# A change to a kernel

A Trainium2 kernel in raw Bass. Each change is traced through the code before it is run; then its result is given, and at the end why.

## The inputs

From the reference program:

~~~python
D_MODEL = 1024
BATCH = 1
SEQ = 128
DEPTH = 1
DEC_BATCH = 1
DEC_SEQ = 512
PAST_LEN = 256
GRID_W = 64
D_ATTN = D_MODEL // 2
HEAD_DIM = 64
N_HEADS_A = D_ATTN // HEAD_DIM
WIN_ROWS = 8
WIN_COLS = 16
D_POOL = D_MODEL // 4
POOL_WINDOWS = (2, 4, 8, 16)
POOL_GROUP_DIM = D_POOL // len(POOL_WINDOWS)
D_CONV = D_MODEL // 4
CONV_WIDTH = 31
D_MIX = D_ATTN + D_POOL + D_CONV
D_IN = 3 * D_ATTN + D_POOL + 2 * D_CONV
N_EXPERTS = 16
N_GROUPS = 4
EXPERTS_PER_GROUP = N_EXPERTS // N_GROUPS
TOP_K = 2
D_FF = 512
EPS = 1e-6
kernel_name = "hybrid_natten_pool_conformer_moe_diffusion_step"
_drawn_inputs = setup_inputs
def setup_inputs(seed: int = 0) -> dict:
    key = jax.random.key(seed)
    ks = jax.random.split(key, 32)
    def nrm(k, shape, s):
        return jax.random.normal(k, shape, jnp.float32) * s
    return {
        "x_prompt": nrm(ks[0], (BATCH, SEQ, D_MODEL), 1.0),
        "x_sample": nrm(ks[1], (DEC_BATCH, DEC_SEQ, D_MODEL), 1.0),
        "cache_k": nrm(ks[2], (DEC_BATCH, DEPTH, PAST_LEN, N_HEADS_A, HEAD_DIM), 1.0),
        "cache_v": nrm(ks[3], (DEC_BATCH, DEPTH, PAST_LEN, N_HEADS_A, HEAD_DIM), 1.0),
        "c": nrm(ks[4], (DEC_BATCH, D_MODEL), 1.0),
        "c_ctx": nrm(ks[5], (D_MODEL,), 1.0),
        "w_ada": nrm(ks[6], (DEPTH, D_MODEL, 6 * D_MODEL), 0.5 * D_MODEL ** -0.5),
        "b_ada": nrm(ks[7], (DEPTH, 6 * D_MODEL), 0.02),
        "norm1_g": 1.0 + nrm(ks[8], (DEPTH, D_MODEL), 0.1),
        "norm2_g": 1.0 + nrm(ks[9], (DEPTH, D_MODEL), 0.1),
        "w_in": nrm(ks[10], (DEPTH, D_MODEL, D_IN), D_MODEL ** -0.5),
        "w_out": nrm(ks[11], (DEPTH, D_MIX, D_MODEL), D_MIX ** -0.5),
        "rpb": nrm(ks[12], (DEPTH, N_HEADS_A, 2 * WIN_ROWS - 1, 2 * WIN_COLS - 1), 0.1),
        "pool_w": nrm(ks[13], (DEPTH, len(POOL_WINDOWS), POOL_GROUP_DIM, POOL_GROUP_DIM), POOL_GROUP_DIM ** -0.5),
        "pool_scale": 1.0 + nrm(ks[14], (DEPTH, D_POOL), 0.1),
        "conv_w": nrm(ks[15], (DEPTH, CONV_WIDTH, D_CONV), CONV_WIDTH ** -0.5),
        "conv_b": nrm(ks[16], (DEPTH, D_CONV), 0.02),
        "conv_ln_g": 1.0 + nrm(ks[17], (DEPTH, D_CONV), 0.1),
        "conv_ln_b": nrm(ks[18], (DEPTH, D_CONV), 0.02),
        "conv_pw_w": nrm(ks[19], (DEPTH, D_CONV, D_CONV), D_CONV ** -0.5),
        "conv_pw_b": nrm(ks[20], (DEPTH, D_CONV), 0.02),
        "w_router": nrm(ks[21], (D_MODEL, N_EXPERTS), D_MODEL ** -0.5),
        "b_router": nrm(ks[22], (N_EXPERTS,), 0.01),
        "moe_w_gate": nrm(ks[23], (DEPTH, N_EXPERTS, D_MODEL, D_FF), D_MODEL ** -0.5),
        "moe_w_up": nrm(ks[24], (DEPTH, N_EXPERTS, D_MODEL, D_FF), D_MODEL ** -0.5),
        "moe_w_down": nrm(ks[25], (DEPTH, N_EXPERTS, D_FF, D_MODEL), D_FF ** -0.5),
        "final_g": 1.0 + nrm(ks[26], (D_MODEL,), 0.1),
    }
def setup_inputs(seed=0):
    import zlib
    import numpy as np
    out = dict(_drawn_inputs(seed))
    spreads = {}
    factors = {'cache_k': 3.01,
     'rpb': 8.0,
     'pool_scale': 2.688,
     'conv_b': 6.061,
     'conv_ln_g': 2.879,
     'conv_ln_b': 6.258,
     'conv_pw_b': 8.0}
    for name, (base, spread) in spreads.items():
        noise = np.random.default_rng([zlib.crc32(name.encode()), seed]).standard_normal(out[name].shape)
        drawn = base * np.exp(spread * noise) if base else spread * noise
        out[name] = __import__('jax').numpy.asarray(drawn.astype(out[name].dtype))
    for name, factor in factors.items():
        out[name] = (out[name] * factor).astype(out[name].dtype)
    return out
~~~

## The kernel

This version passes the check below. Parts that the changes do not touch are left out, as marked.

~~~python
from contextlib import ExitStack
import numpy as np
import concourse.bass as bass
from concourse import mybir
from concourse.alu_op_type import AluOpType as ALU
ACT = mybir.ActivationFunctionType
F32 = mybir.dt.float32
U32 = mybir.dt.uint32
I32 = mybir.dt.int32
AX = mybir.AxisListType
P = 128
D = 1024
# ... lines 13 to 16 left out
TT = NTOK // P
ROWS, COLS = 8, 64
G, GC = 8, 8
H, DH = 8, 64
DA = H * DH
# ... lines 22 to 49 left out
CW = [("ident", P), ("tri", P), ("ones", P), ("iota", P), ("tok", TT), ("tie", 16),
      ("edge", 32), ("invw", 2), ("cols2", 2), ("mask", 3 * 256), ("thr", 8)]
# ... lines 52 to 66 left out
    _o += _w
NCW = _o
def shape_constants():
    c = np.zeros((P, CWID), np.float32)
    def put(name, v):
        c[:, CO[name][0]:CO[name][1]] = v
    p = np.arange(P)
    put("ident", np.eye(P))
    put("tri", p[:, None] < p[None, :])
    put("ones", 1.0)
    put("iota", p[None, :])
    put("tok", p[:, None] + P * np.arange(TT)[None, :])
    put("tie", (np.arange(4)[None, :] < np.arange(4)[:, None]).reshape(1, 16))
    e = np.ones((P, 2, 2, 8))
    w_of = np.array([[2, 4], [8, 16]])
    for ch in range(2):
        for half in range(2):
            w = w_of[ch, half]
            for i in range(8):
                e[64 * half:64 * half + 64, ch, 0, i] = w / min(w, i + w // 2)
                e[64 * half:64 * half + 64, ch, 1, i] = w / min(w, 8 - i + w // 2)
    put("edge", e.reshape(P, 32))
# ... lines 89 to 97 stand in the diff
        kcol = (2 * t - 1 + gk) * 8 + kc
        cs = np.clip(qcol - WC // 2, 0, COLS - WC)
        ok = (kcol[None] >= cs[:, None]) & (kcol[None] < cs[:, None] + WC) & (kcol[None] >= 0) & (kcol[None] < COLS)
        m[:, v] = np.where(ok, 0.0, NEG)
    put("mask", m.reshape(P, 768))
    return c
def fill_plan():
    plan = [(("vec",), "D")]
    plan += [(("xT", i, h), "AD"[h]) for i in range(TT) for h in range(2)]
    for j in (0, 2):
        plan += [(("ada", j), "A"), (("adT", j), "A")]
    plan += [(("cw",), "D")]
    for j in (1, 3):
        plan += [(("ada", j), "A"), (("adT", j), "A")]
    plan += [(("pa", m), "A") for m in range(4)] + [(("pac",), "A"), (("ada", 4), "A")]
    plan += [(("g", m), "A") for m in range(2)] + [(("gc",), "A"), (("adT", 4), "A"), (("ada", 5), "A")]
    plan += [(("q", m), "A") for m in range(4)] + [(("qc",), "A"), (("adT", 5), "A"), (("ada", 6), "A")]
    plan += [(("ck", i), "A") for i in range(2)]
    plan += [(("k", m), "A") for m in range(4)] + [(("kc",), "A"), (("adT", 6), "A"), (("ada", 7), "A")]
    plan += [(("mu",), "D"), (("muc",), "D")]
    plan += [(("v", m), "A") for m in range(2)] + [(("var",), "D"), (("varc",), "D")]
    plan += [(("v", m), "A") for m in range(2, 4)] + [(("vc",), "A"), (("adT", 7), "A"), (("ada", 8), "A")]
# ... lines 120 to 142 left out
PAIRS = 4 * H
# ... lines 144 to 152 left out
LAST = {3: ("pac",), 4: ("gc",), 0: ("qc",), 1: ("kc",), 2: ("vc",)}
# ... lines 154 to 163 left out
def build(nc, t):
# ... lines 165 to 187 left out
    ss = sb("ss", [P, 3, TT])
# ... lines 189 to 193 left out
    def K(name):
        return cst[:, CO[name][0]:CO[name][1]]
    def V(name):
        return (vecT if name in dict(VR) else cwT)[:, VO[name][0]:VO[name][0] + VO[name][1]]
    ident = K("ident")
    hT = ra[:, :].rearrange("p (k n) -> p k n", k=KD)
    bc = ra[:, 0:4096].rearrange("p (b n) -> p b n", b=4)
    cuts, o = [], 0
    for n in (4 * NTOK, 4 * 640, 4 * PAST, 4 * NCTX, 4 * 520, 520, 2 * 520, 512, H * 256, 1024, 2048, 1024):
        cuts.append(rb[:, o:o + n])
        o += n
    assert o <= 16984
    qT, kT, kcT, kpT = (v.rearrange("p (m n) -> p m n", m=4) for v in cuts[0:4])
    vl = cuts[4].rearrange("p (j h e) -> p j h e", j=4, h=H)
    vp = cuts[5].rearrange("p (h e) -> p h e", h=H)
    vc = cuts[6].rearrange("p (j h e) -> p j h e", j=2, h=H)
    at = cuts[7]
    raw = cuts[8].rearrange("p (h r w) -> p h r w", h=H, r=8)
    bm = cuts[9].rearrange("p (b n) -> p b n", b=4)
    pr = cuts[10].rearrange("p (b n) -> p b n", b=4)
    pts = cuts[11].rearrange("p (b n) -> p b n", b=2)
    hT0 = cuts[9].rearrange("p (k n) -> p k n", k=KD)
    ckr = cuts[10][:, 0:1024].rearrange("p (j n) -> p j n", j=2)
# ... lines 217 to 221 left out
    before = rb[:, 13568 + 10 * NT:13568 + 10 * NT + (TT + 1) * NE]
# ... lines 223 to 228 left out
    yc = re[:, 0:e0].rearrange("p (m n) -> p m n", m=2)
    sg = re[:, e0:e1].rearrange("p (m n) -> p m n", m=2)
    acc = re[:, e1:e2].rearrange("p (m n) -> p m n", m=2)
    df = re[:, e2:e3].rearrange("p (m n) -> p m n", m=2)
    rs = re[:, 0:NTOK]
    mrow = re[0:64, 5312:5440]
    vrow, cwrow, rprow = re[:, 5000:5128], re[:, 5128:5256], re[:, 5256:5304]
    h2T = re[:, 0:5120].rearrange("p (k n) -> p k n", k=KD)
    xg = rc[:, 0:2048].rearrange("p (b n) -> p b n", b=2)
    xt = rc[:, 2048:4096].rearrange("p (b k n) -> p b k n", b=2, k=KD)
    hid = rc[:, 4096:5120].rearrange("p (b n) -> p b n", b=2)
    yo = re[:, 0:2048].rearrange("p (b n) -> p b n", b=2)
    gs = re[:, 2048:3072].rearrange("p (b n) -> p b n", b=2)
    hidT = re[:, 3072:4096].rearrange("p (b n) -> p b n", b=2)
    wset = [[slots[:, s, :] for s in EVEN], [odd[:, q, :] for q in range(3)]]
    fy = slots[:, :, :].rearrange("p a b -> p (a b)")[:, 0:2 * TT * D].rearrange("p (c k n) -> p c k n", c=TT, k=2)
    pa_, pb_ = ra[:, 4096:4416], ra[:, 4416:4736]
    rw = re[:, 5120:5440]
    S = {n: sem(n) for n in """cst_in vec_in cw_in small_in poolw_in cachek_in cachev_in rpb_in rpad_out rwin_out raw_in bc_in bc2_in
        psum_full evac_a evac_d cond_zero cond_ready ssq_ready ms_ready sqrt_ready xn_ready mod_ready h_ready h0_ready
        pads_ready rpad_ready ones_ready tap_done df_ready sq_ready sd_ready yn_ready
# ... lines 250 to 256 stand in the diff
    x_in = [sem(f"x_in{i}") for i in range(TT)]
    h2_out = [sem(f"h2_out{i}") for i in range(2)]
    xg_in = [sem(f"xg_in{i}") for i in range(2)]
    y_out = [sem(f"y_out{i}") for i in range(2)]
    fy_in = [sem(f"fy_in{i}") for i in range(TT)]
    def chained(eng, name):
        n = [0]
        def link(ins):
            n[0] += 1
            ins.then_inc(S[name], 1)
            eng.wait_ge(S[name], n[0])
        return link
    def filled(eng, *key):
        eng.wait_ge(S["psum_full"], NTH[key] + 1)
        return bank[BANK[key]]
# ... lines 272 to 280 stand in the diff
    def over_tiles(eng, body, over_body=None):
        for n in range(NE):
            body(n // 2, n % 2)
        eng.wait_ge(S["oi_ready"], 1)
        more = eng.value_load(oi[0:1, 0:1], min_val=0, max_val=MAXOV)
        for b in range(2):
            with eng.If(more > b):
                (over_body or body)(NE // 2, b)
        with eng.If(more > 2):
            with eng.Fori(NE // 2 + 1, NE // 2 + MAXOV // 2) as i:
                for b in range(2):
                    with eng.If(more > i * 2 + (b - NE)):
                        (over_body or body)(i, b)
                eng.nop()
    def turn(i, b):
        return 2 * i + b if isinstance(i, int) else NE
    def place(n):
        return VISIT[n] if n < NE else n
    def cap(n):
        return CAP[VISIT[n]] if n < NE else P
    def pieces(n):
        return {P: 1, 96: 6, 64: 2}[cap(n)]
    def stored(b, n):
        return 16 * sum(pieces(m) for m in range(b, min(n, NE), 2))
    def y_stored(i, b):
        if isinstance(i, int):
            return stored(b, 2 * i + b) + 16 * max(0, i - NE // 2)
        return i * 16 + (stored(b, NE) - 16 * (NE // 2))
    block = ctx.enter_context(nc.Block())
    @block.sync
    def _(sp):
        sp.dma_start(cst[:, :], t["consts"]).then_inc(S["cst_in"], 16)
# ... lines 313 to 321 stand in the diff
                sp.dma_start(pww[:, :, :], t["conv_pw_w"][0].rearrange("(k p) n -> p k n", p=P)).then_inc(S["small_in"], 16)
                sp.dma_start(wr[:, :, :], t["w_router"].rearrange("(k p) n -> p k n", p=P)).then_inc(S["small_in"], 16)
                sp.dma_start(br[:, :], t["b_router"].rearrange("(a n) -> a n", a=1).to_broadcast([P, NE])).then_inc(S["small_in"], 16)
            if n == 7:
                sp.dma_start(ckr[:, :, :], t["cache_k"][0, 0].rearrange("(j p) h e -> p j (h e)", p=P)).then_inc(S["cachek_in"], 16)
                for j in range(2):
                    sp.dma_start(vc[:, j, :, 0:DH], t["cache_v"][0, 0, j * P:(j + 1) * P]).then_inc(S["cachev_in"], 16)
            if BEFORE[n] is not None:
                sp.wait_ge(S["psum_full"], NTH[LOADS[BEFORE[n]][1]] + 1)
            kind, j = key
            if kind == "ada":
                src = t["w_ada"][0].rearrange("(k p) n -> p k n", p=P)[:, :, 512 * j:512 * j + 512]
            elif kind == "in":
                src = t["w_in"][0].rearrange("(k p) n -> p k n", p=P)[:, :, 512 * j:min(512 * j + 512, 2304)]
            else:
                src = t["w_out"][0].rearrange("(k p) n -> p k n", p=P)[:, 4 * j:4 * j + 4, :]
            if n == 9:
                sp.wait_ge(S["zeros_ready"], 1)
                for q in range(NE, BIG):
                    sp.dma_start(t["yd"][q * P:(q + 1) * P, :], cuts[11]).then_inc(S["zeros_out"], 16)
                for q in range(NE):
                    if CAP[q] < P:
                        sp.dma_start(t["yd"][q * P + CAP[q]:(q + 1) * P, :], cuts[11][0:P - CAP[q], :]).then_inc(S["zeros_out"], 16)
# ... lines 345 to 395 left out
            sp.wait_ge(S["gu_full"], tile * 2 + 2)
            load(b, 1, e)
            sp.wait_ge(S["y_full"], tile * 2 + 2)
            load(b, 2, e)
        for b in range(2):
            with sp.If(more > b):
                load_more(b, NE - 2 + b, b)
            store(b, NE - 2 + b)
        def over_pair(i):
            for b in range(2):
                with sp.If(more > i * 2 + (2 + b)):
                    load_more(b, i * 2 + (NE + b), i * 2 + (2 + b))
                with sp.If(more > i * 2 + b):
                    store(b, i * 2 + (NE + b))
                    sp.wait_ge(y_out[b], i * 16 + (stored(b, NE) + 16))
                    sp.sem_inc(S["over_stored"], 1)
        over_pair(0)
        with sp.If(more > 2):
            with sp.Fori(1, MAXOV // 2) as i:
                over_pair(i)
                sp.nop()
        for b in range(2):
# ... lines 418 to 434 stand in the diff
        sc = nc.scalar
        def evac(out, in_, func=ACT.Copy, last=True, **kw):
            ins = sc.activation(out, in_, func, **kw)
            if last:
                ins.then_inc(S["evac_a"], 1)
        o = 0
        for name, rows in VR:
            src = t[name]
            if len(src.shape) == 2:
                src = src[0]
            act.dma_start(vrow[o:o + rows, :], src.rearrange("(a p) -> a p", p=P)).then_inc(S["vec_in"], 16)
            o += rows
        emptied(act, "vec")
        act.wait_ge(S["cond_zero"], 1)
        sc.activation(cond[:, :, 0], V("c_ctx"), ACT.Silu)
        sc.activation(cond[:, :, 1], V("c"), ACT.Silu).then_inc(S["cond_ready"], 1)
        def ada(j):
            if j:
                filled(act, "adT", {2: 0, 1: 2, 3: 1}.get(j, j - 1))
            b = filled(act, "ada", j)
            evac(adr[:, :], b[:, 0:P])
        def adT(j):
            b = filled(act, "adT", j)
# ... lines 458 to 464 stand in the diff
        ins.then_inc(S["ssq_ready"], 1)
        act.wait_ge(S["ms_ready"], 1)
        sc.activation(ss[:, 1, :], ss[:, 0, :], ACT.Sqrt).then_inc(S["sqrt_ready"], 1)
        for i in range(TT):
            b = filled(act, "xT", i, 0)
            evac(hT[:, 0:4, i * P:(i + 1) * P], b[:, :].rearrange("p (k n) -> p k n", k=4))
        for j in (0, 2, 1, 3):
            ada(j)
            adT(j)
        act.wait_ge(S["pads_ready"], 2)
        for m in range(4):
            b = filled(act, "pa", m)
            dst = up[:, m, PADP:PADP + NLAT] if m < 2 else yc[:, m - 2, HALO:HALO + NLAT]
            evac(group(dst), ungroup(b[:, :]))
        b = filled(act, "pac")
        four = b[:, :].rearrange("p (m n) -> p m n", m=4)
        evac(up[:, :, CTXP + PADP:CTXP + PADP + NCTX], four[:, 0:2], last=False)
        evac(yc[:, :, CTXC + HALO:CTXC + HALO + NCTX], four[:, 2:4])
        ada(4)
        for m in range(2):
            b = filled(act, "g", m)
# ... lines 486 to 490 left out
        for m in range(4):
            b = filled(act, "q", m)
            evac(qT[:, m, 0:NLAT], b[:, :], scale=DH ** -0.5)
        b = filled(act, "qc")
        evac(qT[:, :, NLAT:NTOK], b[:, :].rearrange("p (m n) -> p m n", m=4), scale=DH ** -0.5)
# ... lines 496 to 506 left out
        b = filled(act, "kc")
# ... lines 508 to 511 left out
        def swish():
            act.wait_ge(S["yn_ready"], 1)
            for m in range(2):
                for dst, src in ((sg[:, m, 0:NLAT], acc[:, m, 0:NLAT]),
                                 (sg[:, m, NLAT:NTOK], acc[:, m, CTXC:CTXC + NCTX])):
                    ins = sc.activation(dst, src, ACT.Silu, scale=V("conv_ln_g")[:, m:m + 1], bias=V("conv_ln_b")[:, m:m + 1])
            ins.then_inc(S["act_ready"], 1)
        emptied(act, "muc")
        sc.activation(sg[:, :, 0:NLAT], acc[:, :, 0:NLAT], ACT.Square)
        sc.activation(sg[:, :, NLAT:NTOK], acc[:, :, CTXC:CTXC + NCTX], ACT.Square).then_inc(S["sq_ready"], 1)
        for j in range(4):
            b = filled(act, "v", j)
            evac(vl[:, j, :, 0:DH], b[:, :].rearrange("p (h e) -> p h e", h=H))
            if j == 2:
                emptied(act, "varc")
                sc.activation(rs, rs, ACT.Sqrt).then_inc(S["sd_ready"], 1)
        swish()
        b = filled(act, "vc")
        evac(vp[:, :, 0:DH], b[:, :].rearrange("p (h e) -> p h e", h=H))
# ... lines 531 to 534 left out
        for m in range(2):
            b = filled(act, "pl", m)
            evac(ungroup(mT[:, 4 + m, 0:NLAT]), group(b[:, :]), ACT.Identity, scale=V("pool_scale")[:, m:m + 1])
        b = filled(act, "plc")
        for m in range(2):
            evac(mT[:, 4 + m, NLAT:NTOK], b[:, m * P:(m + 1) * P], ACT.Identity, last=m == 1,
                 scale=V("pool_scale")[:, m:m + 1])
# ... lines 542 to 558 left out
        for i in range(STEPS):
            for u in (i, i + 1) if i < PAIRS and i % 2 == 0 else ():
# ... lines 561 to 563 left out
                sc.activation(pr[:, u % 4, 0:256], pr[:, u % 4, 0:256], ACT.Exp, bias=nmx)
# ... lines 565 to 573 left out
            if i > PAIRS and BESIDE.get(i - 1, "-")[0] == "Sc":
                j = BESIDE[i - 1][1]
                emptied(act, "Sc", j)
                sc.activation(pr[:, j, :], pr[:, j, :], ACT.Exp).then_inc(S["expc_done"], 1)
# ... lines 578 to 583 left out
        def rms2(i):
# ... lines 585 to 587 left out
            sc.activation(junk2, x[:, i, :], ACT.Square, accum_out=ss[:, 0, i:i + 1]).then_inc(S["ssq2_ready"], 1)
            act.wait_ge(S["ms2_ready"], i + 1)
            sc.activation(ss[:, 1, i:i + 1], ss[:, 0, i:i + 1], ACT.Sqrt).then_inc(S["sqrt2_ready"], 1)
# ... lines 591 to 596 left out
        for i in range(1, TT + LAG):
# ... lines 598 to 601 left out
            if i >= LAG:
                c = i - LAG
                if c == TT - LAG:
                    emptied(act, "lg", c - 1)
                    sc.activation(rw[:, 0:c * NE], rw[:, 0:c * NE], ACT.Sigmoid).then_inc(S["aff_ready"], 1)
                b = filled(act, "lg", c)
                evac(rw[:, c * NE:(c + 1) * NE], b[:, 0:NE], ACT.Copy if c < TT - LAG else ACT.Sigmoid)
        def xt_out(i, b):
# ... lines 610 to 612 left out
            sc.activation(xt[:, b, 0:4, 0:c], bank[0][:, :].rearrange("p (k n) -> p k n", k=4)[:, :, 0:c],
                          ACT.Copy).then_inc(S["xt_evac_a"], 1)
        def tiles(i, b):
# ... lines 616 to 618 left out
            w = 512 if c == P else 4 * c
            sc.activation(gs[:, b, 0:w], bank[2][:, 0:w], ACT.Silu).then_inc(S["silu_done"], 1)
            xt_out(i + b, 1 - b)
            act.wait_ge(S["hidT_full"], i * 4 + (2 * b + 1))
            ge(act, "y_full", i * 4 + (2 * b - 2))
            w = 128 if c == 64 else 256
            sc.activation(hidT[:, b, 0:w], bank[6][:, 0:w], ACT.Copy).then_inc(S["hidT_evac_a"], 1)
            act.wait_ge(S["y_full"], i * 4 + (2 * b + 1))
            ge(act, y_out[b], y_stored(i, b))
            w = 256 if c == 64 else 512
            sc.activation(yo[:, b, 0:w], bank[4][:, 0:w], ACT.Copy).then_inc(S["y_evac_a"], 1)
        xt_out(0, 0)
        over_tiles(act, tiles)
        def gate(c):
            act.wait_ge(fy_in[c], 32)
            sc.activation(fy[:, c, 0, :], fy[:, c, 0, :], ACT.Copy, scale=wts[:, 0, c:c + 1]).then_inc(S["first_ready"], 1)
        gate(0)
        gate(1)
        for d in range(TT):
            act.wait_ge(S["x2_ready"], d + 1)
            sc.activation(fy[:, d, 1, :], x[:, d, :], ACT.Square, accum_out=ss[:, 0, d:d + 1]).then_inc(S["ssq3_ready"], 1)
            if d + 2 < TT:
# ... lines 641 to 649 stand in the diff
        v = nc.vector
        def evac(out, in_):
            v.tensor_copy(out, in_).then_inc(S["evac_d"], 1)
        b = filled(dve, "vec")
        evac(vecT[:, :], b[:, 0:NVEC])
        dve.wait_ge(S["ssq_ready"], 1)
        v.tensor_scalar(ss[:, 0, :], ss[:, 0, :], 1.0 / D, EPS, ALU.mult, ALU.add).then_inc(S["ms_ready"], 1)
        dve.wait_ge(S["sqrt_ready"], 1)
        link(v.reciprocal(ss[:, 2, :], ss[:, 1, :]))
        for i in range(TT):
            if i >= 2:
                filled(dve, "xT", i - 2, 1)
            v.tensor_scalar(xn[:, i % 2, :], x[:, i, :], ss[:, 2, i:i + 1], None, ALU.mult).then_inc(S["xn_ready"], 1)
            if i >= 1:
                b = filled(dve, "xT", i - 1, 1)
                evac(hT[:, 4:8, (i - 1) * P:i * P], b[:, :].rearrange("p (k n) -> p k n", k=4))
        b = filled(dve, "xT", TT - 1, 1)
        evac(hT[:, 4:8, (TT - 1) * P:TT * P], b[:, :].rearrange("p (k n) -> p k n", k=4))
        b = filled(dve, "cw")
        evac(cwT[:, :], b[:, 0:NCW])
        emptied(dve, "xT", TT - 1, 0)
        emptied(dve, "xT", TT - 1, 1)
# ... lines 672 to 697 left out
        for key, a, w in (("var", 0, NLAT), ("varc", NLAT, NCTX)):
# ... lines 699 to 706 left out
        def norm(u):
# ... lines 708 to 718 left out
            v.tensor_tensor(dst, ob[:, :, 0:DH],
                            rw[:, 4 * u:4 * u + 4].unsqueeze(2).to_broadcast([P, 4, DH]), ALU.mult).then_inc(S["o_free"], 1)
        def prompt_scores(j):
# ... lines 722 to 725 left out
            v.tensor_tensor(pr[:, j, :].rearrange("p (h n) -> p h n", h=4), four,
                            st[:, 0, 4 * j:4 * j + 4].unsqueeze(2).to_broadcast([P, 4, P]),
                            ALU.subtract).then_inc(S["evac_d"], 1)
        def add_mixed(i, hf):
# ... lines 730 to 733 left out
            link(v.tensor_tensor(b[:, :], b[:, :], bc[:, 0 if i < 4 else 1, cols], ALU.mult))
            v.tensor_tensor(x[:, i, cols], x[:, i, cols], b[:, :], ALU.add).then_inc(S["evac_d"], 1)
        beside = {"Sc": prompt_scores, "wo": add_mixed}
        for i in range(STEPS):
            if i < PAIRS:
# ... lines 739 to 743 left out
                link(v.tensor_tensor_reduce(pr[:, i % 4, 0:256], b[:, 0:256], bm[:, i % 4, :], 1.0, st[:, 0, i:i + 1],
# ... lines 745 to 750 left out
        for i in range(TT):
# ... lines 752 to 758 left out
            v.tensor_scalar(ss[:, 0, i:i + 1], ss[:, 0, i:i + 1], 1.0 / D, EPS, ALU.mult, ALU.add).then_inc(S["ms2_ready"], 1)
            dve.wait_ge(S["sqrt2_ready"], i + 1)
            link(v.reciprocal(ss[:, 2, i:i + 1], ss[:, 1, i:i + 1]))
# ... lines 762 to 768 left out
            ins = v.scalar_tensor_tensor(h2[:, i % 2, :], x[:, i, :], ss[:, 2, i:i + 1],
                                         bc[:, 2, :] if i < 4 else bc2[:, 0, :], ALU.mult, ALU.mult)
# ... lines 771 to 785 left out
        def beats(values, groups, out):
            w = 16 * groups
            mine = values.rearrange("p (g e) -> p g e", g=groups).unsqueeze(3).to_broadcast([P, groups, 4, 4])
            other = values.rearrange("p (g e) -> p g e", g=groups).unsqueeze(2).to_broadcast([P, groups, 4, 4])
# ... lines 790 to 792 left out
            tie = K("tie").unsqueeze(1).to_broadcast([P, groups, 16])
# ... lines 794 to 800 left out
        link(v.tensor_tensor(sel[:, 0:early].rearrange("p (i e) -> p i e", i=TT - 1),
                             aff[:, 0:early].rearrange("p (i e) -> p i e", i=TT - 1),
                             br[:, :].unsqueeze(1).to_broadcast([P, TT - 1, NE]), ALU.add))
# ... lines 804 to 811 left out
        in_g = ing.unsqueeze(2).to_broadcast([P, TT * NG, EPG])
# ... lines 813 to 825 left out
        def pick(dst, vals):
            w = two.rearrange("p (k i e) -> p k i e", k=2, i=TT)
            link(v.tensor_tensor(w, hot.rearrange("p k (i e) -> p k i e", i=TT),
                                 vals.unsqueeze(1).to_broadcast([P, 2, TT, NE]), ALU.mult))
# ... lines 830 to 834 left out
        link(v.tensor_tensor(no_later, K("iota")[:, 0:NE].unsqueeze(1).to_broadcast([P, NE, NE]),
                             K("iota")[:, 0:NE].unsqueeze(2).to_broadcast([P, NE, NE]), ALU.is_le))
# ... lines 837 to 848 left out
        link(v.tensor_copy(base[:, 0:2], K("iota")[:, 0:2]))
        link(v.scalar_tensor_tensor(key, rows, float(NE), K("iota")[:, 0:NE], ALU.mult, ALU.subtract))
        link(v.tensor_tensor(pairs, key[:, 2:NE].unsqueeze(1).to_broadcast([P, 14, 14]),
                             key[:, 2:NE].unsqueeze(2).to_broadcast([P, 14, 14]), ALU.is_gt))
# ... lines 853 to 861 left out
        link(v.tensor_tensor(over5, excess.unsqueeze(2).to_broadcast([P, NE, 5]),
                             K("thr")[:, 0:5].unsqueeze(1).to_broadcast([P, NE, 5]), ALU.is_gt))
        link(v.tensor_reduce(nov, over5, AX.X, ALU.add))
        sums = room[:, 336:592].rearrange("p (e f) -> p e f", f=NE)
        link(v.tensor_tensor(sums, nov.unsqueeze(1).to_broadcast([P, NE, NE]),
# ... lines 867 to 871 left out
        link(v.tensor_tensor(hits, hot.rearrange("p k (i e) -> p (k i) e", e=NE).unsqueeze(1).to_broadcast([P, 3, 2 * TT, NE]),
                             tab.unsqueeze(2).to_broadcast([P, 3, 2 * TT, NE]), ALU.mult))
# ... lines 874 to 878 left out
        link(v.tensor_tensor(over4, ov.rearrange("p k i -> p (k i)").unsqueeze(2).to_broadcast([P, 2 * TT, 4]),
                             K("thr")[:, 1:5].unsqueeze(1).to_broadcast([P, 2 * TT, 4]), ALU.is_ge))
# ... lines 881 to 892 left out
        link(v.tensor_tensor(th, K("iota")[:, 0:NT].unsqueeze(1).unsqueeze(1).to_broadcast([P, 2, TT, NT]),
                             til.unsqueeze(3).to_broadcast([P, 2, TT, NT]), ALU.is_equal))
        v.tensor_tensor(th, th, K("tok").unsqueeze(1).unsqueeze(3).to_broadcast([P, 2, TT, NT]),
                        ALU.mult).then_inc(S["tiles_hot"], 1)
        for k in range(2):
            v.tensor_tensor(rowhot[:, k * TT:(k + 1) * TT, :], K("iota").unsqueeze(1).to_broadcast([P, TT, P]),
                            row[:, k].unsqueeze(2).to_broadcast([P, TT, P]), ALU.is_equal).then_inc(S["rows_hot"], 1)
# ... lines 900 to 904 left out
        jj = K("iota")[:, 0:MAXOV].unsqueeze(2).to_broadcast([P, MAXOV, NE])
        def row16(ap):
            return ap.unsqueeze(1).to_broadcast([P, MAXOV, NE])
# ... lines 908 to 911 left out
        link(v.tensor_tensor(tv, tv, row16(K("iota")[:, 0:NE]), ALU.mult))
        link(v.tensor_reduce(names[:, 1:1 + MAXOV], tv, AX.X, ALU.add))
        link(v.tensor_tensor(pairs, K("iota")[:, 2:NE].unsqueeze(2).to_broadcast([P, 14, 14]),
                             base[:, 2:NE].unsqueeze(1).to_broadcast([P, 14, 14]), ALU.is_equal))
        link(v.tensor_tensor(pairs, pairs, K("iota")[:, 2:NE].unsqueeze(1).to_broadcast([P, 14, 14]), ALU.mult))
# ... lines 917 to 933 left out
            c = cap(turn(i, b))
            dve.wait_ge(S["silu_done"], i * 2 + (b + 1))
            dve.wait_ge(S["gu_full"], i * 4 + (2 * b + 2))
            ge(dve, "hidT_full", i * 4 + (2 * b - 2))
            for cols in {P: (slice(0, 256), slice(256, 512)), 96: (slice(0, 256), slice(256, 384)),
                         64: (slice(0, 128), slice(128, 256))}[c]:
                v.tensor_tensor(hid[:, b, cols], gs[:, b, cols], bank[3][:, cols], ALU.mult).then_inc(S["hid_done"], 1)
            dve.wait_ge(S["hidT_full"], i * 4 + (2 * b + 2))
            ge(dve, "y_full", i * 4 + (2 * b - 2))
            a, w = {P: (256, 256), 96: (256, 128), 64: (128, 128)}[c]
            v.tensor_copy(hidT[:, b, a:a + w], bank[7][:, 0:w]).then_inc(S["hidT_evac_d"], 1)
            xt_out(i + b, 1 - b)
            dve.wait_ge(S["y_full"], i * 4 + (2 * b + 2))
            ge(dve, y_out[b], y_stored(i, b))
            a, w = (256, 256) if c == 64 else (512, 256 if c == 96 else 512)
            v.tensor_copy(yo[:, b, a:a + w], bank[5][:, 0:w]).then_inc(S["y_evac_d"], 1)
        xt_out(0, 0)
        over_tiles(dve, tiles)
        def mean_square(c):
            dve.wait_ge(S["ssq3_ready"], c + 1)
            v.tensor_scalar(ss[:, 0, c:c + 1], ss[:, 0, c:c + 1], 1.0 / D, EPS, ALU.mult, ALU.add).then_inc(S["ms3_ready"], 1)
# ... lines 955 to 960 stand in the diff
            link(v.scalar_tensor_tensor(fy[:, c, 0, :], fy[:, c, 1, :], wts[:, 1, c:c + 1], fy[:, c, 0, :],
                                        ALU.mult, ALU.add))
            if c >= 1:
                mean_square(c - 1)
            link(v.tensor_tensor(fy[:, c, 0, :], fy[:, c, 0, :], bc[:, 0 if c < 4 else 1, :], ALU.mult))
# ... lines 966 to 983 stand in the diff
            if len(src.shape) == 2:
                src = src[0]
            o = VO[name][0]
            pool.dma_start(cwrow[o:o + rows, :], src.rearrange("(a p) -> a p", p=P)).then_inc(S["cw_in"], 16)
        g.memset(poolw[:, :, :], 0.0).then_inc(S["rpad_ready"], 1)
        g.memset(vl[:, :, :, DH:DH + 1], 1.0)
        g.memset(vc[:, :, :, DH:DH + 1], 1.0)
        g.memset(vp[:, :, DH:DH + 1], 1.0).then_inc(S["ones_ready"], 1)
        g.memset(rc[:, 0:2 * LP], 0.0).then_inc(S["pads_ready"], 1)
        g.memset(cuts[11], 0.0).then_inc(S["zeros_ready"], 1)
        pool.wait_ge(S["rpad_ready"], 1)
        for q in range(4):
            a, m = 64 * (q % 2), q // 2
            pool.dma_start(poolw[a:a + 64, m, a:a + 64], t["pool_w"][0, q]).then_inc(S["poolw_in"], 16)
        pool.wait_ge(S["rpb_in"], 16)
        pool.dma_start(t["rpad"], rprow[0:120, :]).then_inc(S["rpad_out"], 16)
        filled(pool, "xT", TT - 1, 1)
        g.memset(re[:, 0:e0], 0.0).then_inc(S["pads_ready"], 1)
        def modulation(vec, a=0, n=KD):
            emptied(pool, "adT", 2 * vec + (a + n) // 4 - 1)
            m = mod[:, vec, :, a:a + n]
            def both(rows):
                return rows.unsqueeze(1).to_broadcast([P, 2, n])
            ins = g.tensor_tensor(m, m, both(V("b_ada")[:, 8 * vec + a:8 * vec + a + n]), ALU.add)
            if vec in (1, 4):
                link(ins)
                link(g.tensor_scalar(m, m, 1.0, None, ALU.add))
                ins = g.tensor_tensor(m, m, both(V("norm1_g" if vec == 1 else "norm2_g")[:, a:a + n]), ALU.mult)
            ins.then_inc(S["mod_ready"], 1)
        pool.wait_ge(S["evac_d"], 1)
        for a in (0, 4):
            modulation(0, a, 4)
            modulation(1, a, 4)
        pool.wait_ge(S["h_ready"], KD)
        g.tensor_copy(hT0[:, :, 0:64], hT[:, :, NLAT - 64:NLAT])
# ... lines 1019 to 1032 stand in the diff
            p = slice(64 * half, 64 * half + 64)
            for a, b, w in seg:
                link(g.tensor_scalar(df[p, m, b:b + w], src[p, m, a:a + w], K("invw")[p, m:m + 1], None, ALU.mult))
        pool.wait_ge(S["cst_in"], 16)
        link(g.tensor_tensor(s1[:, :, 1:LP], up[:, :, 0:LP - 1], up[:, :, 1:LP], ALU.add))
        mean(s1, 0, 0)
        link(g.tensor_tensor(s2[:, :, 2:LP - 1], s1[:, :, 1:LP - 2], s1[:, :, 3:LP], ALU.add))
        mean(s2, 0, 1)
        link(g.tensor_tensor(s1[:, :, 4:LP - 3], s2[:, :, 2:LP - 5], s2[:, :, 6:LP - 1], ALU.add))
        mean(s1, 1, 0)
        link(g.tensor_tensor(s2[:, :, 8:LP - 7], s1[:, :, 4:LP - 11], s1[:, :, 12:LP - 3], ALU.add))
        mean(s2, 1, 1)
        edge = K("edge").rearrange("p (m s n) -> p m s n", m=2, s=2)
        for a, b, w in seg:
            link(g.tensor_tensor(df[:, :, b:b + 8], df[:, :, b:b + 8], edge[:, :, 0, :], ALU.mult))
            link(g.tensor_tensor(df[:, :, b + w - 8:b + w], df[:, :, b + w - 8:b + w], edge[:, :, 1, :], ALU.mult))
            ins = g.tensor_tensor(df[:, :, b:b + w], df[:, :, b:b + w], up[:, :, a:a + w], ALU.subtract)
        ins.then_inc(S["df_ready"], 1)
        modulation(2)
        modulation(3)
        emptied(pool, "vc")
        pool.dma_start(t["new_v"][0, 0], vp[:, :, 0:DH]).then_inc(S["vcache_out"], 16)
        emptied(pool, "ko")
        pool.dma_start(t["new_k"][0, 0].rearrange("n h e -> n (h e)"), at).then_inc(S["kcache_out"], 16)
        def row(vec, who):
            r = (2 * vec + who) * KD
            return t["modr"][r:r + KD, :].rearrange("a b -> (a b)").unsqueeze(0).to_broadcast([P, D])
        pool.wait_ge(S["raw_in"], 16 * 16)
        for s in range(PAIRS):
            if s >= 4:
# ... lines 1063 to 1071 stand in the diff
            if s == 16:
                modulation(5)
            if s == 22:
                emptied(pool, "modT")
                pool.dma_start(t["modr"], mrow).then_inc(S["mrow_out"], 16)
            if s == 25:
                pool.wait_ge(S["mrow_out"], 16)
                for q, (vec, who) in enumerate(((0, 1), (0, 0), (2, 1), (1, 1))):
                    pool.dma_start(bc[:, q, :], row(vec, who)).then_inc(S["bc_in"], 16)
        emptied(pool, "aT", 4)
        for q, vec in enumerate((2, 1)):
            pool.dma_start(bc2[:, q, :], row(vec, 0)).then_inc(S["bc2_in"], 16)
        for i in range(TT):
            if i < TT - 1:
                pool.wait_ge(S["hn_ready"], i + 1)
                g.tensor_tensor(h2[:, i % 2, :], h2[:, i % 2, :], bc[:, 3, :], ALU.add).then_inc(S["h2_ready"], 1)
                pool.wait_ge(S["h2_ready"], i + 1)
            else:
                pool.wait_ge(S["h2_last"], 1)
            pool.dma_start(t["h2d"][i * P:(i + 1) * P, :], h2[:, i % 2, :]).then_inc(h2_out[i % 2], 16)
        for q, src in enumerate((row(3, 1), row(3, 0), t["final_g"].rearrange("(a n) -> a n", a=1).to_broadcast([P, D]))):
            pool.dma_start(bc[:, q, :], src).then_inc(S["bcend_in"], 16)
# ... lines 1094 to 1098 left out
            if isinstance(tile, int):
                c, at_n = cap(tile), slice(place(tile), place(tile) + 1)
            g.tensor_copy(gi[:, b:b + 1], ridx[:, at_n]).then_inc(S["gi_ready"], 1)
            pool.wait_ge(S["gi_ready"], tile + 1)
            pool.sem_inc(S["gi_seen"], 1)
            g.indirect_dma_start(xg[0:c, b, :], None, t["h2d"],
                                 bass.IndirectOffsetOnAxis(ap=gi[0:c, b:b + 1], axis=0)).then_inc(xg_in[b], 16)
        gather(0, 0)
        gather(1, 1)
        def tiles(i, b):
            pool.wait_ge(S["xt_full"], i * 4 + (2 * b + 2))
            gather(b, i * 2 + (2 + b))
        def overflow(i, b):
            tiles(i, b)
            pool.wait_ge(xg_in[b], i * 16 + 32)
            pool.sem_inc(S["xg_seen"], 1)
        over_tiles(pool, tiles, overflow)
        for b in range(2):
            pool.wait_ge(xg_in[b], 16 * (NE // 2 + 1))
        pool.wait_ge(S["moe_stored"], 1)
        for c in range(TT):
# ... lines 1120 to 1129 stand in the diff
        mm = nc.tensor.matmul
        def take(*key):
            n = NTH[key]
            if key in ASIDE:
                if key[1] == 3:
                    emptied(pe, key[0], 1)
            elif n >= RING:
                emptied(pe, *PLAN[n - RING][0])
            return bank[BANK[key]]
        def give(ins):
            ins.then_inc(S["psum_full"], 1)
        def slot(*key):
            n = LOADNO[key]
            pe.wait_ge(w_slot[SLOT[n]], 16 * SLOT[:n + 1].count(SLOT[n]))
            return slots[:, SLOT[n], :]
        def transposes(key, tiles):
            b = take(*key)
            for q, ap in enumerate(tiles):
                ins = nc.tensor.transpose(b[:, q * P:(q + 1) * P], ap, ident)
            give(ins)
        pe.wait_ge(S["vec_in"], 16 * len(VR))
        pe.wait_ge(S["cst_in"], 16)
# ... lines 1152 to 1218 left out
        project(0, "q", "qc")
# ... lines 1220 to 1224 left out
        project(1, "k", "kc")
        adT(6)
        ada(7)
        def channel_sums(key, pieces):
            b = take(key)
            for m, ap in enumerate(pieces):
                ins = mm(b[:, 0:ap.shape[1]], K("ones"), ap, start=m == 0, stop=m == 1)
# ... lines 1232 to 1237 left out
        for j in range(5):
# ... lines 1239 to 1243 left out
            if j == 1:
                pe.wait_ge(S["sq_ready"], 1)
                channel_sums("var", [sg[:, m, 0:NLAT] for m in range(2)])
# ... lines 1247 to 1305 left out
        for i in range(STEPS):
            if i < PAIRS and i % 2 == 0:
                tile, h = i // H, i % H
# ... lines 1309 to 1321 left out
            if 4 <= i < PAIRS + 4:
                s = i - 4
                tile, h = s // H, s % H
# ... lines 1325 to 1371 left out
        mm(b[:, 0:n], K("tri"), sel2, start=True, stop=True)
        give(mm(b[:, n:2 * n + NE], K("ones"), before, start=True, stop=True))
# ... lines 1374 to 1485 left out
_INS = ["x_prompt", "x_sample", "cache_k", "cache_v", "c", "c_ctx", "w_ada", "b_ada", "norm1_g", "norm2_g", "w_in",
        "w_out", "rpb", "pool_w", "pool_scale", "conv_w", "conv_b", "conv_ln_g", "conv_ln_b", "conv_pw_w",
        "conv_pw_b", "w_router", "b_router", "moe_w_gate", "moe_w_up", "moe_w_down", "final_g"]
_OUTS = [("y_prompt", (1, NCTX, D)), ("y_sample", (1, NLAT, D)), ("new_k", (1, 1, NCTX, H, DH)),
         ("new_v", (1, 1, NCTX, H, DH))]
_SCRATCH = [("h2d", (NTOK, D)), ("yd", (BIG * P, D)), ("modr", (64, P)), ("rpad", (120, 48)), ("rwin", (8, H, 8, 48))]
# ... lines 1492 to 1508 left out
~~~

## The check

Each version is built for the chip and then run in the instruction-level simulator with its race detector on. The run must end, and the outputs must be finite and agree with the reference within bounds. A version can fail by a data race, a semaphore race, a deadlock, NaN or inf, wrong values, a read of memory that it has not written, or a refusal by the build. The simulator fills memory that was never written with NaN and refuses most reads of bytes that still belong to an earlier tile.

## Change 1, to the kernel above

~~~diff
--- before.py
+++ after.py
@@ -89,9 +89,9 @@
     put("invw", 1.0 / w_of.T[p // 64])
     put("cols2", 0.0)
     put("thr", P * np.arange(8)[None, :])
-    gq, qc = p // 64, p % 8
+    gq, qc = p // 64, p % 64 // 8
     k = np.arange(256)
-    gk, kc = k // 64, k % 8
+    gk, kc = k // 64, k % 64 // 8
     m = np.zeros((P, 3, 256))
     for v, t in enumerate((0, 1, 3)):
         qcol = (2 * t + gq) * 8 + qc
@@ -250,7 +250,7 @@
         act_ready bm_ready smax_done pv_done o_free expc_done mrow_out kcache_out vcache_out
         ssq2_ready ms2_ready sqrt2_ready hn_ready h2_ready h2_last aff_ready tiles_hot rows_hot route_ready ridx_ready oi_ready
         xt_full xt_evac_a xt_evac_d gu_full silu_done hid_done hidT_full hidT_evac_a hidT_evac_d y_full y_evac_a y_evac_d bcend_in
-        first_ready x2_ready ssq3_ready ms3_ready sqrt3_ready rms3_ready xn3_ready out_ready last_ready out_done
+        first_ready x2_ready ssq3_ready ms3_ready sqrt3_ready rms3_ready out_ready out_done
         zeros_ready zeros_out moe_stored over_stored gi_seen xg_seen gi_ready dve_chain pool_chain act_chain""".split()}
     w_slot = [sem(f"w_slot{i}") for i in range(3)]
     w_odd = [sem(f"w_odd{i}") for i in range(3)]
@@ -272,9 +272,11 @@
     def emptied(eng, *key):
         eng.wait_ge(S["evac_a" if WHO[key] == "A" else "evac_d"], TURN[key])
     def group(ap):
-        return ap.rearrange("p (r g c) -> p g r c", r=ROWS, g=G)
+        return ap.rearrange("p (r g c) -> p g c r", r=ROWS, g=G)
     def ungroup(ap):
-        return ap.rearrange("p (g r c) -> p g r c", r=ROWS, g=G)
+        return ap.rearrange("p (g c r) -> p g c r", r=ROWS, g=G)
+    def tile_rows(ap):
+        return ap.rearrange("(r i c) d -> i c r d", r=ROWS, i=TT - 1)
     def ge(eng, s, n):
         if not (isinstance(n, int) and n <= 0):
             eng.wait_ge(S[s] if isinstance(s, str) else s, n)
@@ -313,9 +315,7 @@
         for n, (key, _) in enumerate(LOADS):
             for i in range(TT) if n == 0 else ():
                 if i < 4:
-                    for g in range(2):
-                        sp.dma_start(x[64 * g:64 * g + 64, i, :],
-                                     t["x_sample"][0].rearrange("(r g c) d -> g r c d", r=ROWS, g=G)[2 * i + g]).then_inc(x_in[i], 16)
+                    sp.dma_start(x[:, i, :], tile_rows(t["x_sample"][0])[i]).then_inc(x_in[i], 16)
                 else:
                     sp.dma_start(x[:, 4, :], t["x_prompt"][0]).then_inc(x_in[4], 16)
             if n == 6:
@@ -418,17 +418,12 @@
             sp.wait_ge(y_out[b], stored(b, NE))
         sp.sem_inc(S["moe_stored"], 1)
         for c in range(TT):
-            if c < TT - 1:
-                sp.wait_ge(S["out_ready"], c + 1)
-            else:
-                sp.wait_ge(S["last_ready"], 1)
+            sp.wait_ge(S["out_ready"], c + 1)
             if c < 4:
-                for g in range(2):
-                    sp.dma_start(t["y_sample"][0].rearrange("(r g c) d -> g r c d", r=ROWS, g=G)[2 * c + g],
-                                 fy[64 * g:64 * g + 64, c, 1, :]).then_inc(S["out_done"], 16)
+                sp.dma_start(tile_rows(t["y_sample"][0])[c], fy[:, c, 1, :]).then_inc(S["out_done"], 16)
             else:
                 sp.dma_start(t["y_prompt"][0], fy[:, c, 1, :]).then_inc(S["out_done"], 16)
-        sp.wait_ge(S["out_done"], 16 * 9)
+        sp.wait_ge(S["out_done"], 16 * TT)
     @block.scalar
     def _(act):
         link = chained(act, "act_chain")
@@ -458,7 +453,7 @@
             evac(mod[:, j // 2, :, 4 * (j % 2):4 * (j % 2) + 4],
                  b[:, 0:P].rearrange("p (q s) -> p s q", q=4)[:, 0:2, :])
         for i in range(TT):
-            act.wait_ge(x_in[i], 32 if i < 4 else 16)
+            act.wait_ge(x_in[i], 16)
             ins = sc.activation(junk, x[:, i, :], ACT.Square, accum_out=ss[:, 0, i:i + 1])
             if i < TT - 1:
                 link(ins)
@@ -641,9 +636,6 @@
                 gate(d + 2)
             act.wait_ge(S["ms3_ready"], d + 1)
             sc.activation(ss[:, 1, d:d + 1], ss[:, 0, d:d + 1], ACT.Sqrt).then_inc(S["sqrt3_ready"], 1)
-            if d < TT - 1:
-                act.wait_ge(S["rms3_ready"], d + 1)
-                sc.activation(fy[:, d, 1, :], x[:, d, :], ACT.Copy, scale=ss[:, 2, d:d + 1]).then_inc(S["xn3_ready"], 1)
     @block.vector
     def _(dve):
         link = chained(dve, "dve_chain")
@@ -955,6 +947,10 @@
         def inverse(c):
             dve.wait_ge(S["sqrt3_ready"], c + 1)
             v.reciprocal(ss[:, 2, c:c + 1], ss[:, 1, c:c + 1]).then_inc(S["rms3_ready"], 1)
+        def finished(c):
+            dve.wait_ge(S["rms3_ready"], c + 1)
+            v.scalar_tensor_tensor(fy[:, c, 1, :], x[:, c, :], ss[:, 2, c:c + 1], bc[:, 2, :],
+                                   ALU.mult, ALU.mult).then_inc(S["out_ready"], 1)
         dve.wait_ge(S["bcend_in"], 16 * 3)
         for c in range(TT):
             dve.wait_ge(S["first_ready"], c + 1)
@@ -966,18 +962,18 @@
             if c >= 1:
                 inverse(c - 1)
             v.tensor_tensor(x[:, c, :], x[:, c, :], fy[:, c, 0, :], ALU.add).then_inc(S["x2_ready"], 1)
+            if c >= 1:
+                finished(c - 1)
         mean_square(TT - 1)
         inverse(TT - 1)
-        dve.wait_ge(S["rms3_ready"], TT)
-        v.scalar_tensor_tensor(fy[:, TT - 1, 1, :], x[:, TT - 1, :], ss[:, 2, TT - 1:TT], bc[:, 2, :],
-                               ALU.mult, ALU.mult).then_inc(S["last_ready"], 1)
+        finished(TT - 1)
     @block.gpsimd
     def _(pool):
         link = chained(pool, "pool_chain")
         g = nc.gpsimd
         g.memset(cond[:, :, :], 0.0).then_inc(S["cond_zero"], 1)
         link(g.memset(rprow[0:120, :], 0.0))
-        pool.dma_start(rprow[0:120, 8:8 + 31], t["rpb"][0].rearrange("h a b -> (h a) b")).then_inc(S["rpb_in"], 16)
+        pool.dma_start(rprow[0:120, 0:31], t["rpb"][0].rearrange("h a b -> (h a) b")).then_inc(S["rpb_in"], 16)
         pool.dma_start(cwrow[0:2 * TAPS, :], t["conv_w"][0].rearrange("k (m p) -> (k m) p", p=P)).then_inc(S["cw_in"], 16)
         for name, rows in VR2:
             src = t[name]
@@ -1019,14 +1015,19 @@
         g.tensor_copy(hT0[:, :, 64:128], hT[:, :, 0:64]).then_inc(S["h0_ready"], 1)
         pool.wait_ge(S["rpad_out"], 16)
         rp = t["rpad"].rearrange("(h a) w -> h a w", h=H)
+        flat = t["rwin"].rearrange("q h a w -> (q h a w)")
+        pool.wait_ge(S["zeros_ready"], 1)
+        pool.dma_start(flat[0:8].unsqueeze(0), cuts[11][0:1, 0:8]).then_inc(S["rwin_out"], 16)
+        pool.dma_start(flat[8 + 16384:24576].rearrange("(a b) -> a b", a=8), cuts[11][0:8, 0:1023]).then_inc(S["rwin_out"], 16)
         for qr in range(ROWS):
-            pool.dma_start(t["rwin"][qr], rp[:, 7 - qr:15 - qr, :]).then_inc(S["rwin_out"], 16)
-        pool.wait_ge(S["rwin_out"], 16 * ROWS)
+            pool.dma_start(flat[8 + 2048 * qr:8 + 2048 * qr + 2048].rearrange("(h a w) -> h a w", h=H, a=8),
+                           rp[:, 7 - qr:15 - qr, 0:32]).then_inc(S["rwin_out"], 16)
+        pool.wait_ge(S["rwin_out"], 16 * (ROWS + 2))
         for gq in range(2):
             for qc in range(GC):
                 a = 15 - 8 * gq - qc
-                pool.dma_start(cuts[8][64 * gq + qc:64 * gq + 64:8, :].rearrange("p (n w) -> p n w", w=32),
-                               t["rwin"].rearrange("q h a w -> q (h a) w")[:, :, a:a + 32]).then_inc(S["raw_in"], 16)
+                pool.dma_start(cuts[8][64 * gq + 8 * qc:64 * gq + 8 * qc + 8, :],
+                               flat[a:a + 16384].rearrange("(q n) -> q n", q=ROWS)).then_inc(S["raw_in"], 16)
         emptied(pool, "pac")
         seg = ((PADP, 0, NLAT), (CTXP + PADP, NLAT, NCTX))
         def mean(src, m, half):
@@ -1063,9 +1064,9 @@
                 pool.wait_ge(S["smax_done"], s - 3)
             tile, h = s // H, s % H
             var = (0, 1, 1, 2)[tile]
-            g.tensor_tensor(bm[:, s % 4, :].rearrange("p (g r c) -> p g r c", g=4, r=8),
-                            raw[:, h, :, :].rearrange("p r (g c) -> p g r c", g=4),
-                            K("mask")[:, 256 * var:256 * var + 256].rearrange("p (g r c) -> p g r c", g=4, r=8),
+            g.tensor_tensor(bm[:, s % 4, :].rearrange("p (g c r) -> p g c r", g=4, r=8),
+                            raw[:, h, :, :].rearrange("p r (g c) -> p g c r", g=4),
+                            K("mask")[:, 256 * var:256 * var + 256].rearrange("p (g c r) -> p g c r", g=4, r=8),
                             ALU.add).then_inc(S["bm_ready"], 1)
             if s == 11:
                 modulation(4)
@@ -1120,10 +1121,6 @@
             for k in range(2):
                 g.indirect_dma_start(fy[:, c, k, :], None, t["yd"],
                                      bass.IndirectOffsetOnAxis(ap=slot_u[:, k, c:c + 1], axis=0)).then_inc(fy_in[c], 16)
-        pool.wait_ge(S["bcend_in"], 48)
-        for c in range(TT - 1):
-            pool.wait_ge(S["xn3_ready"], c + 1)
-            g.tensor_tensor(fy[:, c, 1, :], fy[:, c, 1, :], bc[:, 2, :], ALU.mult).then_inc(S["out_ready"], 1)
         pool.wait_ge(S["vcache_out"], 16)
     @block.tensor
     def _(pe):
~~~

### Trace

1. Hunks in order.
- `shape_constants`: `qc`, `kc` become `p % 64 // 8`, `k % 64 // 8`.
- Semaphores: `xn3_ready`, `last_ready` dropped.
- `group`/`ungroup` order becomes g, c, r; `tile_rows` added.
- SP load: one DMA per sample tile into `x[:, i, :]`.
- SP store: one `out_ready` wait per tile, one DMA each, end wait `16 * TT`.
- ACT: `x_in` wait is 16; the last-phase `ACT.Copy` and its wait are removed.
- DVE: `finished(c)` added, for all tiles.
- Pool: rpb lands at `rprow` columns 0:31; `rwin` is written flat with zero head and tail; 16 `raw` DMAs are re-addressed.
- Pool: `bm` add uses g, c, r.
- Pool: end multiply loop and its waits removed.

2. Sample load. `"(r i c) d -> i c r d"` with r=8, i=4 gives c=16. Tile 0 has shape [16, 8, 1024], 128 rows. Partition p is 8*c + r and holds grid column 16*i + c, row r. The old code put an [8, 8, 1024] source onto 64 partitions, so this kind of shape split was already present. The SBUF side steps partitions in dim 0 only, as the Trainium skill's DMA rules require. Each `x_in[i]` has one increment of 16 against `act.wait_ge(x_in[i], 16)`. Tile 4 was already 16. The counts meet.

3. Token numbering. A sample token in tile order is 128*i + 8*c + r = 8*col + r. `ungroup` splits a 512-wide PSUM row as (g c r): g*64 + c*8 + r, again 8*col + r. `group` walks a natural buffer with steps g 8, c 1, r 64. For n=0, 1, 8, 511 the natural indices are 0, 64, 1, 511. Both views are [P, 8, 8, 8], so each has three free dims in the same element order. The `pa` evacuation into `up`/`yc` therefore restores natural order, and `ungroup(mT...)`, `group(b)` returns to tile order. Other uses, among them the second conv product, are left out; the helpers change together.

4. Are the halo copies still right? `hT0[:, :, 0:64]` takes tokens 448..511, which are columns 56..63. The other half takes 0..63, columns 0..7. These are whole groups in both orders. Key window t starts at group 2t-1 with 256 keys, ordered group, column, row. That is what `gk = k // 64`, `kc = k % 64 // 8` say. For p=127: gq=1, qc=7. For k=255: gk=3, kc=7. For t=0, gk=0, kcol is negative and masked, so the wrapped halo is harmless. All eight rows are inside the row window, so no row mask is wanted.

5. `rwin` size: 8*8*8*48 = 24576 elements. The writes are [0, 8), then eight blocks of 2048 covering [8, 16392), then [16392, 24576), which is 8184 = 8*1023. They are disjoint and cover everything. Each block is (h 8, a 8, w 32), fed by `rp[:, 7 - qr:15 - qr, 0:32]`: qr=0 takes rows 7..14, qr=7 takes 0..7. Column 31 of `rprow` comes from the memset, linked before the rpb DMA. `rpad` gets `rprow[0:120, :]` after `rpb_in`. No byte read is unwritten.

6. The `raw` read. `a = 15 - 8 * gq - qc` runs from 15 (0,0) to 0 (1,7). The slice ends at 16399 at most, in bounds. Row q, head h, key row r, w gives block element 2048q + 256h + 32r + (w + a - 8). The last term is w + 7 - 8gq - qc. The wanted bias column is kcol - qcol + 15 = (8gk - 8 + kc) - (8gq + qc) + 15, the same with w = 8gk + kc. Checks: p=0, w=8 gives 15, centre; p=127, w=23 gives 15, centre. Bias row is r - qr + 7, matching the block. The partition is 64gq + 8qc + q, so qr = p % 8, in agreement with step 3. Destination width is `H*256` = 2048, equal to n.

7. Can the index leave 0..31 and pick a neighbour row's bias? Yes: p=127, w=0 gives -8, so it reads the end of the preceding 32-element run. It is finite, and at the very start it is the zeroed head. A column inside a 16-wide window that contains the query differs by at most 15, hence index 0..30. Everything outside is at `NEG` in the mask. A few units of rpb (8 times 0.1 normal) do not lift it if `NEG` is large; its definition is left out, but legitimate bias values were already added to masked columns.

8. Ordering for `rwin`. The memset of `cuts[11]` increments `zeros_ready`, now waited on by Pool before both zero DMAs; the memset stands earlier in the same stream, so there is no cycle. `rwin_out` receives 10 increments of 16 and the wait is `16 * (ROWS + 2)` = 160, the full total, with no intermediate wait to be met by the wrong DMA. `raw` DMAs are issued only after it. `raw_in` gets 16 DMAs against `16 * 16`.

9. Could `pts` (the same `cuts[11]`) be written while the zero DMA still reads? The 160 wait stands on Pool before any `bm_ready` increment. Probability transposes need the exponentials, hence `smax_done`, hence `bm_ready`. The read is finished by then.

10. `bm` add. Output is contiguous (g c r); raw `p r (g c) -> p g c r` is [P, 4, 8, 8] with steps 8, 1, 32; the mask has the same shape. All are SBUF F32, with no PSUM operand on GpSimd. For k=255: r=7, w=31. The matching mask column is 255.

11. Last phase, DVE against ACT. c=0: wait `first_ready` 1, compute, `x2_ready` 1. ACT d=0: Square into `fy[:, 0, 1, :]`, `gate(2)`, wait `ms3_ready` 1. DVE c=1: `first_ready` 2 came from `gate(1)`; `mean_square(0)` waits `ssq3_ready` 1; `inverse(0)` waits `sqrt3_ready` 1; `x2_ready` 2; `finished(0)` waits `rms3_ready` 1. Middle c=3: `first_ready` 4 needs `gate(3)`, issued at d=1 after `x2_ready` 2. Last c=4 needs `gate(4)` at d=2, before its ms3 wait. The tail then does 4. There is no cycle.

12. Hazards of `finished(c)`. It overwrites `fy[:, c, 1, :]`, which ACT wrote as junk; `ssq3_ready` c+1 was waited on in `mean_square(c)`. The DVE read of the same bytes precedes `x2_ready`, through the linked op. Its `x[:, c, :]` was written before `x2_ready`, seen by ACT, and returned by `ssq3_ready`. That covers the Trainium skill's warning that the Vector engine's drain does not protect a same-engine read. The scalar `ss[:, 2, c:c+1]` is covered by `rms3_ready`. `bc[:, 2, :]` is covered by `bcend_in` 48. Operands are SBUF F32, the same form as the old last tile.

13. Store. `out_ready` rises five times, all from DVE, whose queue is strict FIFO; SP waits 1..5. `out_done` gets 5*16 = 80 = `16 * TT`. The removed Pool loop produced old increments 1..4, now replaced, so no mixed producers remain. Removed ACT waits had only `xn3_ready` as consumer. `tile_rows(...)[c]` is the inverse of the load mapping.

14. Routing. `tok`, `h2d` rows and `slot_u` count tokens in tile order throughout; expert counts do not depend on the permutation. Prompt tile 4 is untouched.

15. Weighing. No printed line yields a fault. The riskiest new access is the sliding read `flat[a:a + 16384]`, closed by the zero head and tail together with `pool.wait_ge(S["rwin_out"], 16 * (ROWS + 2))`. What remains is a left-out line with the old g, r, c order, or a builder objection to the flat patterns. The forecast is a pass.

Verdict before the run: it passes the check (chance of passing: 90 in 100).

### Result

The version passed the check.

## Why change 1 passed

A near version produced NaN or inf:

~~~text
NonfiniteError: scratch_rwin has 7 nan elements, 0.042724609375%
~~~

From that version to this one:

~~~diff
--- before.py
+++ after.py
@@ -1019,5 +1019,5 @@
         pool.wait_ge(S["zeros_ready"], 1)
         pool.dma_start(flat[0:8].unsqueeze(0), cuts[11][0:1, 0:8]).then_inc(S["rwin_out"], 16)
-        pool.dma_start(flat[16400:24576].rearrange("(a b) -> a b", a=8), cuts[11][0:8, 0:1022]).then_inc(S["rwin_out"], 16)
+        pool.dma_start(flat[8 + 16384:24576].rearrange("(a b) -> a b", a=8), cuts[11][0:8, 0:1023]).then_inc(S["rwin_out"], 16)
         for qr in range(ROWS):
             pool.dma_start(flat[8 + 2048 * qr:8 + 2048 * qr + 2048].rearrange("(h a w) -> h a w", h=H, a=8),
~~~

The easiest place to break is the sliding read of `rwin`. Sixteen DMAs read `flat[a:a + 16384]` with `a = 15 - 8 * gq - qc`, from 15 down to 0. The eight row blocks cover only elements 8 to 16391. The reads span 0 to 16398, so they overrun the blocks by 8 in front and 7 behind.

The head DMA writes 0 to 7. The tail DMA starts at `flat[8 + 16384:24576]`, exactly where the last block ends, and its 8 * 1023 = 8184 elements reach the end of the tensor. The wait `16 * (ROWS + 2)` covers all ten writes before the first read.

The near version began its tail at `flat[16400:24576]` (8 * 1022 = 8176), leaving 16392 to 16399 unwritten. The a = 15 read takes 16392 to 16398 of these: seven elements, and 7 / 16384 is the 0.042724609375% of the message. They would land on partition 7, last head and key row, w = 25 to 31, at column distance 17 or more from the query. The mask is only added there, and an added NaN stays NaN.

The deciding rule, every element that a DMA reads as its source from an F32 scratch tensor must have been written, comes from the check's NaN fill and the message. The extents come from the code.

On a chip. No chip run of this version is shown, and a pass in the simulator leaves that open.

The trace in hindsight. The forecast was right. Step 5 decided it: head, eight blocks and tail of 8184 elements cover all 24576. Step 6 bounded the slice end at 16399, and step 8 showed the full total of 160 for `rwin_out`. The pass settles, for the simulator, the doubt about a builder objection to the flat patterns and the doubt about left-out lines keeping the old order. Step 7 rested on the left-out value of `NEG`, step 9 on left-out transposes of the probabilities, and step 14 on left-out routing lines.

To carry over. When a scratch tensor is flattened and read through a sliding window, compute the lowest and highest element over all offsets and match both ends, element by element, against the writes, including those whose values a later additive mask is meant to discard.
